# A hybrid transformer block: two attentions, gated mix, squared-ReLU feed-forward

A Trainium2 kernel in Tile, and a series of changes to it. Each change is traced through the code, then its result is given.

The kernel runs one transformer block over 1024 tokens: two attention branches, a sigmoid-gated mix, an output projection with residual, and a squared-ReLU feed-forward. Most operands are split into a float32r high part and a remainder, and `mm3` adds three TensorE matmuls into PSUM for each product. Both feed-forward layers combine quadrant products: the first layer stores activations to DRAM tiles `ud[f]`, and the second accumulates seven products in `R[1]` to `R[7]` over eight chunks in the order of `ORDER`, while a tail handles the last chunk of `CHUNKS` with plain matmuls. Tagged pools with fixed `bufs` hold the working tiles; a slot is taken at a tile's first write and freed after its last reader. The code is traced under `tc.manual_schedule()`, and waits between engines come from the recorded tile accesses.

## The inputs

The reference program's inputs, by name, type and shape:

~~~text
x: float32 [1, 1024, 1024]
norm_mix_pre: float32 [1024]
w_in: float32 [1024, 5152]
b_gate: float32 [2048]
mla_q_norm: float32 [512]
mla_w_uq: float32 [512, 768]
mla_kv_norm: float32 [256]
mla_w_ukv: float32 [256, 1024]
w_o_a: float32 [256, 1024]
w_o_b: float32 [512, 1024]
w_out: float32 [1024, 1024]
norm_mix_post: float32 [1024]
norm_mlp_pre: float32 [1024]
w_ff1: float32 [1024, 4096]
w_ff2: float32 [4096, 1024]
norm_mlp_post: float32 [1024]
~~~

## The kernel

This version passes the check below. Parts that the changes do not touch are left out, as marked.

~~~python
from contextlib import ExitStack
import numpy as np
import concourse.bass as bass
import concourse.tile as tile
from concourse import mybir
from concourse.masks import make_identity
from concourse._compat import with_exitstack
F32 = mybir.dt.float32
F32R = mybir.dt.float32r
AF = mybir.ActivationFunctionType
ALU = mybir.AluOpType
AX = mybir.AxisListType
P = 128
S = 1024
D = 1024
KT = D // P
TT = S // P
EPS = 1e-6
BIG = 3.0e38
NEG = -1.0e30
HA = 64
NJ = 4
NQK = 384
QR, KVR, ROPE = 512, 256, 32
BH, BQK, BV = 8, 96, 64
A_SCALE = HA ** -0.5
B_SCALE = BQK ** -0.5
DFF = 4096
def f32(ap):
    return ap.bitcast(F32)
class Filler:
    def __init__(self, gen):
        self.gen, self.credit = gen, 0.0
    def run(self, ns):
        self.credit += ns
        while self.credit > 0 and self.gen is not None:
            try:
                self.credit -= next(self.gen)
            except StopIteration:
                self.gen = None
    def unit(self):
        while self.gen is not None:
            try:
                if next(self.gen) == 0:
                    break
            except StopIteration:
                self.gen = None
        self.credit = 0.0
@with_exitstack
def tile_hybrid_block(ctx: ExitStack, tc: tile.TileContext, a: dict):
    nc = tc.nc
    V, C, G, PE, SP = nc.vector, nc.scalar, nc.gpsimd, nc.tensor, nc.sync
    def pool(stack, name, side="left", **kw):
        return stack.enter_context(tc.tile_pool(name=name, bufs=1, side=side, reuse_waits="tile", **kw))
    def psum_pool(stack, name):
        return stack.enter_context(tc.tile_pool(name=name, bufs=1, space=bass.MemoryType.PSUM, reuse_waits="tile"))
    ctx.enter_context(tc.manual_schedule())
    const = pool(ctx, "const")
    dram = ctx.enter_context(tc.tile_pool(name="dram", bufs=1, space=bass.MemoryType.DRAM))
    zg = [dram.tile([P, S], F32, name=f"zg{i}") for i in range(2 * KT)]
    hd = [dram.tile([P, D], F32, name=f"hd{i}") for i in range(TT)]
    ud = [dram.tile([P, S], F32, name=f"ud{i}") for i in range(DFF // P)]
    st_ps = ExitStack()
    ps = [psum_pool(st_ps, "psA")]
    def wide(name, tag="w", bufs=1):
        return ps[0].tile([P, 1024], F32, tag=tag, name=name, bufs=bufs)
    nbank = [3]
    def bank(name, tag="n", bufs=None):
        return ps[0].tile([P, 512], F32, tag=tag, name=name, bufs=bufs or nbank[0])
    def split(hi, lo, src, sub=None):
        C.copy(hi, src)
        (sub or V).tensor_sub(lo, src, f32(hi))
    def mm3(out, lhs, rhs, first, last):
        (lh, ll), (rh, rl) = lhs, rhs
        PE.matmul(out, lh, rh, start=first, stop=False)
        PE.matmul(out, lh, rl, start=False, stop=False)
        PE.matmul(out, ll, rh, start=False, stop=last)
    gpre = const.tile([P, KT], F32, name="gpre")
    SP.dma_start(gpre, a["g_pre"])
    ident = const.tile([P, P], F32, name="ident")
    make_identity(nc, ident)
    mhalf = const.tile([P, TT], F32, name="mhalf")
    G.memset(mhalf, -0.5)
    bgate = const.tile([P, 2 * KT], F32, name="bgate")
    r = const.tile([P, TT], F32, name="r")
    rr = const.tile([P, TT], F32, name="rr")
    r1 = const.tile([P, TT], F32, name="r1")
    r2 = const.tile([P, TT], F32, name="r2")
    def rsqrt(out, v):
        G.tensor_tensor(out, v, mhalf[:, :v.shape[1]], op=ALU.pow)
    st_oA, st_oB = ExitStack(), ExitStack()
    oA_pool = pool(st_oA, "oA", "right")
    oA = oA_pool.tile([P, 2, S], F32, name="oA")
    rbc = oA_pool.tile([P, S], F32, name="rbc")
    st_xT = ExitStack()
    xT_pool = pool(st_xT, "xT", "right")
    xh = [xT_pool.tile([P, S], F32R, name=f"xh{k}") for k in range(KT)]
    xl = [xT_pool.tile([P, S], F32R, name=f"xl{k}") for k in range(KT)]
    st_w = ExitStack()
    pw = pool(st_w, "pw")
    def fetch(src, rp=pw, bufs=3):
        raw = rp.tile([P, 1024], F32, tag="raw", name="raw", bufs=bufs)
        m = src.shape[-1]
        SP.dma_start(raw[:, :m], src)
        return raw[:, :m]
    def parts(raw, tag="W", size=768, bufs=8, sub=G):
        m = raw.shape[-1]
        hi = pw.tile([P, size], F32R, tag=tag, name=f"{tag}h", bufs=bufs)
        lo = pw.tile([P, size], F32R, tag=tag, name=f"{tag}l", bufs=bufs)
        split(hi[:, :m], lo[:, :m], raw, sub)
        return hi, lo
    def parts_g(raw, sub=G):
        return parts(raw, "wg", 1024, 4, sub)
    class Weight:
        def __init__(self, src, step):
            n = src.shape[-1]
            self.step, self.per = step, (768 // step) * step
            self.src = [src[:, c:min(c + self.per, n)] for c in range(0, n, self.per)]
            self.raw, self.chunks = [], []
        def fetch(self, n=1, **kw):
            for _ in range(n):
                if len(self.raw) < len(self.src):
                    self.raw.append(fetch(self.src[len(self.raw)], **kw))
        def split(self, n=1, sub=G):
            for _ in range(n):
                if len(self.chunks) < len(self.src):
                    if len(self.raw) == len(self.chunks):
                        self.fetch()
                    self.chunks.append(parts(self.raw[len(self.chunks)], sub=sub))
        def __call__(self, i, w=None, o=0):
            c, j = divmod(i * self.step, self.per)
            return tuple(t[:, j + o:j + o + (w or self.step)] for t in self.chunks[c])
    st0 = ExitStack()
    p0 = pool(st0, "p0")
    ss = const.tile([P, TT], F32, name="ss")
# ... lines 136 to 142 left out
    xrow = [fetch(a["x"][t * P:(t + 1) * P, :], p0, 20) for t in range(TT)]
    SP.dma_start(bgate, a["b_gate"])
    for k in range(KT):
        if k % 2 == 0:
# ... lines 147 to 167 left out
    ca = pa.tile([P, TT, 16], F32, name="ca")
    sa = pa.tile([P, TT, 16], F32, name="sa")
    madd = pa.tile([P, 256], F32, name="madd")
    m01 = pa.tile([P, 512], F32, name="m01")
    padd = pa.tile([P, P], F32, name="padd")
    p01 = pa.tile([P, P], F32, name="p01")
    SP.dma_start(ca, a["cos_a"])
    SP.dma_start(sa, a["sin_a"])
    SP.dma_start(madd, a["band_add"])
    SP.dma_start(m01, a["band_01"])
    SP.dma_start(padd, a["par_add"])
    SP.dma_start(p01, a["par_01"])
    def tokens(ap, g, b):
        if g == 0:
            return ap[:, b * P:(b + 1) * P]
        d = 4 if g == 1 else 8
        v = ap.rearrange("p (i d) -> p d i", d=d)
        if g == 1:
            return v[:, b // 2, (b % 2) * P:(b % 2 + 1) * P]
        return v[:, b, :]
    QT = pa.tile([HA + 1, 3, S], F32, name="QT")
    KTt = pa.tile([HA + 1, 3, S], F32, name="KTt")
    def rope_a(t, pp):
        tk = pa.tile([P, NQK], F32, tag="tok", name="tok", bufs=3)
        C.activation(tk, pp[:, :NQK], AF.Copy, scale=r[:, t:t + 1])
        v = tk.rearrange("p (h d) -> p h d", d=HA)
        t1 = pa.tile([P, 6, 16], F32, tag="rt", name="rt1", bufs=2)
        t2 = pa.tile([P, 6, 16], F32, tag="rt2", name="rt2", bufs=2)
        bc = lambda x: x.unsqueeze(1).to_broadcast([P, 6, x.shape[-1]])
        V.tensor_mul(t1, v[:, :, 0:16], bc(ca[:, t, :]))
        V.tensor_mul(t2[:, :, 0:8], v[:, :, 8:16], bc(sa[:, t, 0:8]))
        V.tensor_mul(t2[:, :, 8:16], v[:, :, 0:8], bc(sa[:, t, 8:16]))
        V.tensor_add(v[:, :, 0:16], t1, t2)
        return tk
    def turn_a(t, tk):
        tok = slice(t * P, (t + 1) * P)
        pt = bank("ps_qkT")
        for i in range(3):
            PE.transpose(pt[:, i * P:(i + 1) * P], tk[:, i * P:(i + 1) * P], ident)
        pv = pt[:, :3 * P].rearrange("p (h t) -> p h t", h=3)
        C.copy(QT[0:HA, :, tok], pv[0:HA])
        V.tensor_copy(KTt[0:HA, :, tok], pv[HA:P])
    chores = []
# ... lines 211 to 225 left out
    def proj_v(g, w, after=None):
        for b in range(TT):
            if b % 2 == 0:
                vtile = pa.tile([P, 2, 384], F32, tag="v", name=f"v_{g}_{b}", bufs=12)
# ... lines 230 to 241 left out
    def gate_steps():
# ... lines 243 to 246 left out
        for n in range(2 * KT):
# ... lines 248 to 253 left out
            for hf in range(2):
# ... lines 255 to 266 left out
                z = zp[0].tile([P, 512], F32, tag="pA", name="z", bufs=zp[1])
                V.tensor_mul(z, pp, rbc[:, tok])
                SP.dma_start(zg[n][:, tok], z)
                yield 651 if hf == 0 else 0
    gates = Filler(gate_steps())
    mg = pa.tile([P, 3, TT], F32, name="mg")
    def band(b, n):
        return (64 if b == 0 else 0), (192 if b == n - 1 else 256)
    def other(ap, g, b):
        n = TT if g == 0 else 2
        bb = b if g == 0 else b % 2
        lo, hi = band(bb, n)
        t0 = bb * P - 64 + lo
        if g == 0:
            return ap[:, t0:t0 + hi - lo]
        return ap.rearrange("p (i d) -> p d i", d=4)[:, b // 2, t0:t0 + hi - lo]
    def rounded(g):
        qh = pa.tile([HA, S], F32R, tag="qh", name="qh", bufs=1)
        kh = pa.tile([HA, S], F32R, tag="kh", name="kh", bufs=1)
        V.tensor_copy(qh, QT[0:HA, g, :])
        C.copy(kh, KTt[0:HA, g, :])
        return qh, kh
    def maxima(g, b0, qh, kh):
# ... lines 290 to 301 left out
        for b, dst, mask, m in todo:
            junk = pa.tile([P, 256], F32, tag="junk", name="junk", bufs=1)
            V.tensor_tensor_reduce(out=junk[:, :m], in0=dst, in1=mask, scale=1.0, scalar=-BIG,
                                   op0=ALU.add, op1=ALU.max, accum_out=mg[:, g, b:b + 1])
    def shift_a(g):
        row = QT[HA:HA + 1, 0, :]
        for hf in range(2):
# ... lines 309 to 313 left out
            if g == 0:
                C.copy(row[:, hf * 512:hf * 512 + 512], src)
            else:
                d = 4 if g == 1 else 8
                mine = row.rearrange("p (i d) -> p i d", d=d)[:, :, hf * d // 2:(hf + 1) * d // 2]
                V.tensor_max(mine, src.rearrange("p (d i) -> p i d", d=d // 2), mine)
        if g == 2:
            C.copy(QT[HA:HA + 1, 1, :], row)
            V.tensor_copy(QT[HA:HA + 1, 2, :], row)
    def attend_a(j):
# ... lines 324 to 337 left out
        def pv(g, b, rhs, out, bk):
            lhsT = vt[g, b // 2][:, b % 2, pr * 192 + e * 64:pr * 192 + e * 64 + P]
            PE.matmul(out, lhsT, rhs, start=bk not in seen, stop=False, skip_group_check=True)
            seen.add(bk)
        def scores(g, b0):
            pq = bank("ps_sA")
            pt = pa.tile([P, 512], F32, tag="pA", name="pA", bufs=4)
# ... lines 345 to 398 left out
        mine, its = (slice(0, 64), slice(64, 128)) if e == 0 else (slice(64, 128), slice(0, 64))
        C.copy(oA[mine, pr], po[mine])
        if e == 0:
            Lp[0] = pw.tile([P, 1024], F32, tag="raw", name="Lp", bufs=3)
        V.tensor_copy(Lp[0][mine], po[its])
        if e == 1:
            L = Lp[0]
            def norm(c):
                V.reciprocal(L[:, c:c + 256], L[:, c:c + 256])
                V.tensor_mul(oA[:, pr, c:c + 256], oA[:, pr, c:c + 256], L[:, c:c + 256])
            chores.extend(lambda c=c: norm(c) for c in range(0, S, 256))
    Lp = [None]
    wv1 = Weight(a["w_v"][1], 256)
# ... lines 412 to 431 left out
    for g in (1, 2):
# ... lines 433 to 435 left out
        t_ = pa.tile([P, TT], F32, name=f"r_g{g}")
# ... lines 437 to 466 left out
    kvh = pkv.tile([P, 2, S], F32R, name="kvh")
    kvl = pkv.tile([P, 2, S], F32R, name="kvl")
    Qtok = pb.tile([P, TT, BH * BQK], F32, name="Qtok")
    kpe = pb.tile([P, TT, ROPE], F32, name="kpe")
    st1 = ExitStack()
    p1 = pool(st1, "p1")
    cb = p1.tile([P, TT, 32], F32, name="cb")
    sb = p1.tile([P, TT, 32], F32, name="sb")
    SP.dma_start(cb, a["cos_b"])
    SP.dma_start(sb, a["sin_b"])
    qh = p1.tile([P, 4, S], F32R, name="qh")
    ql = p1.tile([P, 4, S], F32R, name="ql")
    gq = p1.tile([P, QR], F32, name="gq")
    gkv = p1.tile([P, KVR], F32, name="gkv")
    SP.dma_start(gq, a["g_q"].partition_broadcast(P))
    SP.dma_start(gkv, a["g_kv"].partition_broadcast(P))
    def rope_b(v, c, s, n):
        t1 = p1.tile([P, n, 32], F32, tag="rb", name="rb1", bufs=2)
        t2 = p1.tile([P, n, 32], F32, tag="rc", name="rb2", bufs=2)
        V.tensor_mul(t1, v, c)
        V.tensor_mul(t2[:, :, 0:16], v[:, :, 16:32], s[:, :, 0:16])
        V.tensor_mul(t2[:, :, 16:32], v[:, :, 0:16], s[:, :, 16:32])
        V.tensor_add(v, t1, t2)
    def low_rank(parts, rank, gain, dh, dl, extra=0):
        nb = rank // P
        late = []
        def turn(t, qn):
            tok = slice(t * P, (t + 1) * P)
            pt = bank("ps_lrT")
            for i in range(nb):
                PE.transpose(pt[:, i * P:(i + 1) * P], qn[:, i * P:(i + 1) * P], ident)
            split(dh[:, :, tok], dl[:, :, tok], pt[:, :rank].rearrange("p (k t) -> p k t", k=nb))
        for t in range(TT):
# ... lines 500 to 504 left out
            qn = p1.tile([P, QR], F32, tag="qn", name="qn", bufs=3)
            fac = p1.tile([P, 2], F32, tag="fac", name="fac", bufs=3)
# ... lines 507 to 517 left out
            if len(late) > 1:
                turn(*late.pop(0))
        return lambda: turn(*late.pop(0))
    zp[:] = p1, 2
    wq0 = Weight(a["w_q"][:, :3072], 256)
# ... lines 523 to 533 left out
    def w_half(i):
        return lambda k: wq0(2 * k + i) if k < 6 else tuple(t[:, (2 * k + i - 12) * 256:][:, :256] for t in wq1)
    gates.unit()
    gates.unit()
# ... lines 538 to 546 left out
    def up_q(t):
        tok = slice(t * P, (t + 1) * P)
        for c in range(2):
            pp = bank("ps_uq", "d")
            for k in range(4):
                mm3(pp[:, :384], (qh[:, k, tok], ql[:, k, tok]), wuq(k, 384, c * 384), k == 0, k == 3)
            C.copy(Qtok[:, t, c * 384:(c + 1) * 384], pp[:, :384])
        bc = lambda x: x[:, t, :].unsqueeze(1).to_broadcast([P, BH, 32])
        rope_b(Qtok[:, t, :].rearrange("p (h d) -> p h d", d=BQK)[:, :, 64:96], bc(cb), bc(sb), BH)
    for t in range(TT):
# ... lines 557 to 560 left out
    NR = BQK + 1
    KTh = [pk_.tile([NR, S], F32R, name=f"KTh{i}") for i in range(3)]
    KTl = [pk_.tile([NR, S], F32R, name=f"KTl{i}") for i in range(3)]
    QTh = [pk_.tile([NR, S], F32R, name=f"QTh{i}") for i in range(2)]
    QTl = [pk_.tile([NR, S], F32R, name=f"QTl{i}") for i in range(2)]
# ... lines 566 to 578 left out
        def take(e):
            i = (2 * pr + e) % 3
            split(KTh[i][0:64, tok], KTl[i][0:64, tok], pp[e * 64:e * 64 + 64])
        return take
    def queries_b(h, hf):
        e = h % 2
        tok = slice(hf * 512, hf * 512 + 512)
        pq = bank("ps_qB", "d")
        for t in range(4):
            PE.transpose(pq[0:BQK, t * P:(t + 1) * P], Qtok[:, hf * 4 + t, h * BQK:(h + 1) * BQK], ident)
        split(QTh[e][0:BQK, tok], QTl[e][0:BQK, tok], pq[0:BQK])
    mx = {}
    def max_b(h, t):
        if t == 0:
            mx[h] = pk_.tile([P, 2, TT], F32, tag="mx", name="mx", bufs=2)
# ... lines 594 to 600 left out
    def shift_b(h, hf):
        pq = bank("ps_mBT", "d")
        for t in range(4):
            PE.transpose(pq[0:NR, t * P:(t + 1) * P], mx[h][:, 0, hf * 4 + t:hf * 4 + t + 1].to_broadcast([P, NR]), ident)
        C.copy(QTh[h % 2][96:97, hf * 512:hf * 512 + 512], pq[96:97])
    take = [keys_b(0, hf, "n") for hf in range(2)]
    toks = [slice(hf * 512, hf * 512 + 512) for hf in range(2)]
# ... lines 608 to 611 left out
    for hf in range(2):
        C.copy(KTh[0][64:96, toks[hf]], pks[hf][0:ROPE])
        take[hf](0)
    for hf in range(2):
# ... lines 616 to 639 left out
    oB = oB_pool.tile([P, 4, S], F32, name="oB")
    stM = ExitStack()
    pm_ = pool(stM, "pm")
    def values_b(bt, b):
# ... lines 644 to 648 left out
        for u in range(2):
            vtile = pm_.tile([P, 2, 192], F32R, tag="vB", name=f"vB_{bt}_{b}_{u}", bufs=24)
# ... lines 651 to 656 left out
    def scores_b(h, b, hf, on_act):
# ... lines 658 to 660 left out
        pf = pm_.tile([P, 512], F32, tag="pf", name="pf", bufs=2)
        ph = pm_.tile([P, 512], F32R, tag="ph", name="ph", bufs=4)
        pl = pm_.tile([P, 512], F32R, tag="pl", name="pl", bufs=4)
        C.activation(pf, pq, AF.Exp, scale=B_SCALE)
        if on_act:
            C.copy(ph, pf)
        else:
            V.tensor_copy(ph, pf)
        G.tensor_sub(pl, pf, f32(ph))
        return ph, pl
    def end_b(h, hf, po):
        c = slice(hf * 512, hf * 512 + 512)
        mine, its = (slice(0, 64), slice(64, 128)) if h % 2 == 0 else (slice(64, 128), slice(0, 64))
        if h % 2 == 0 and hf == 0:
            LpB[h // 2] = pw.tile([P, 1024], F32, tag="raw", name="LpB", bufs=3)
        C.copy(oB[mine, h // 2, c], po[mine])
        V.tensor_copy(LpB[h // 2][mine, c], po[its])
    def norm_b(pr, c, n=P, rows=slice(0, P)):
        c = slice(c * n, c * n + n)
        V.reciprocal(LpB[pr][rows, c], LpB[pr][rows, c])
        if rows.stop == P:
            V.tensor_mul(oB[:, pr, c], oB[:, pr, c], LpB[pr][:, c])
    LpB, pos = {}, {}
    late = []
    def values_times(h, b, hf, ph, pl):
        if b == 0:
            pos[h, hf] = bank("ps_oB", "o", 2)
        o = slice((h % 2) * 64, (h % 2) * 64 + P)
        vtile = vB[h // 2, b]
        mm3(pos[h, hf], (vtile[:, 0, o], vtile[:, 1, o]), (ph, pl), b == 0, b == TT - 1)
        if b == TT - 1:
            end_b(h, hf, pos[h, hf])
    w_o = []
    oh, ol = {}, {}
    def parts_out(i, src, hi, lo):
        oh[i], ol[i] = hi, lo
        split(hi, lo, src)
    def halves_out(i, src):
        for hf in range(2):
            hi, lo = [pw.tile([P, 768], F32R, tag="W", name="ohw", bufs=8)[:, :512] for _ in range(2)]
            parts_out((i, hf), src[:, hf * 512:hf * 512 + 512], hi, lo)
    def wg_out(i, steps):
        wg = [pw.tile([P, 1024], F32R, tag="wg", name="ohg", bufs=4) for _ in range(2)]
        steps.append(lambda: parts_out(2 + i, oB[:, i], *wg))
    for h in range(BH):
        odd = h % 2
        side = [[] for _ in range(2 * TT)]
        first = 6 if odd else 3
        if h + 1 < BH:
            for hf in range(2):
                if odd:
                    side[2 * hf].append(lambda hf=hf: take.__setitem__(hf, keys_b((h + 1) // 2, hf)))
                    for e in range(2):
                        side[2 * hf + e].append(lambda hf=hf, e=e: take[hf](e))
                side[3 * odd + hf].append(lambda hf=hf: queries_b(h + 1, hf))
                side[(14 if odd else 12) + hf].append(lambda hf=hf: shift_b(h + 1, hf))
            for t in range(TT):
                side[first + t].append(lambda t=t: max_b(h + 1, t))
        else:
            wg_out(1, side[6])
            side[11].append(lambda: halves_out(4, oB[:, 2]))
            side[0].append(lambda: w_o.append(fetch(a["w_o"][0])))
            side[3].append(lambda: w_o.append(parts(w_o.pop())))
            side[4].append(lambda: w_o.append(fetch(a["w_o"][1])))
            side[13].append(lambda: w_o.append(parts(w_o.pop())))
            for c in range(TT):
                side[3 + c + c // 3].append(lambda c=c: norm_b(3, c, rows=slice(0, 64)))
        if h == 5:
            wg_out(0, side[5])
        if h == 6:
            for i in range(2):
                side[2 * i].append(lambda i=i: parts_out(i, oA[:, i], kvh[:, i], kvl[:, i]))
        if h == 0:
            for b in range(TT):
                side[b].append(lambda b=b: values_b(0, b))
        if h == 2:
            for b in range(TT):
                side[2 * b + 1].append(lambda b=b: values_b(1, b))
        if h > 1:
            if not odd:
                for c in range(5):
                    side[11 + c].append(lambda c=c: norm_b(h // 2 - 1, c))
            else:
                for c in range(5, TT):
                    side[(c - 4 if h == 7 else c + 8)].append(lambda c=c: norm_b((h - 2) // 2, c))
        for i in range(2 * TT):
            b, hf = divmod(i, 2)
# ... lines 748 to 767 left out
    last_h = pg.tile([P, S], F32R, name="last_h")
    last_l = pg.tile([P, S], F32R, name="last_l")
    oh[5], ol[5] = last_h, last_l
    def signal(f, hf):
        tok = slice(hf * 512, hf * 512 + 512)
        sg = []
        for i in range(2):
            s_ = pg.tile([P, 512], F32, tag="sg", name="sg", bufs=12)
            SP.dma_start(s_, zg[2 * f + i][:, tok])
            sg.append(s_)
        return sg
    def sigmoids(f):
        for hf in range(2):
            for i, s_ in enumerate(sgs[f, hf]):
                C.activation(s_, s_, AF.Sigmoid, bias=bgate[:, i * KT + f:i * KT + f + 1])
    def parts_w(raw):
        hi, lo = [pg.tile([P, 768], F32R, tag="wo", name="wog", bufs=4) for _ in range(2)]
        split(hi, lo, raw, G)
        return hi, lo
# ... lines 787 to 795 left out
    acth = act_pool.tile([P, KT, S], F32R, name="acth")
    actl = act_pool.tile([P, KT, S], F32R, name="actl")
    st_wo = ExitStack()
    pwo = pool(st_wo, "pwo", "right")
    def parts_o(raw, p, bufs, sub=G):
        hi = p.tile([P, 1024], F32R, tag="wo", name="woh", bufs=bufs)
        lo = p.tile([P, 1024], F32R, tag="wo", name="wol", bufs=bufs)
        split(hi, lo, raw, sub)
        return [(hi[:, :512], lo[:, :512]), (hi[:, 512:], lo[:, 512:])]
    def product(pp, f, hf, ks, w, first, last):
        tok = slice(hf * 512, hf * 512 + 512)
        for k in ks:
            c = slice(k * P, (k + 1) * P)
            o = (oh[k, hf], ol[k, hf]) if k == 4 else (oh[k][:, tok], ol[k][:, tok])
            mm3(pp, (w[0][:, c], w[1][:, c]), o, k == first, k == last)
    def mix(f, hf, pa_, pb_):
        tok = slice(hf * 512, hf * 512 + 512)
        sg = sgs.pop((f, hf))
        for i, pp in enumerate((pa_, pb_)):
            V.tensor_mul(sg[i], pp, sg[i])
        V.tensor_add(sg[0], sg[0], sg[1])
        C.copy(acth[:, f, tok], sg[0])
        G.tensor_sub(actl[:, f, tok], sg[0], f32(acth[:, f, tok]))
    wo = []
    pend = []
    def finish(f, w, pp):
        for hf in range(2):
            product(pp[hf][1], f, hf, range(5, 6), w, 2, 5)
            mix(f, hf, *pp[hf])
# ... lines 825 to 855 left out
    st_q = ExitStack()
    pq_ = pool(st_q, "pq")
    gain = pq_.tile([P, D], F32, name="gain")
    SP.dma_start(gain, a["g_mlp"].partition_broadcast(P))
    HD, HF = KT // 2, DFF // 2 // P
    NOP = 17
    def fetch_f(src, p=None, tag="raw", bufs=4):
        raw = (p or pq_).tile([P, 1024], F32, tag=tag, name="raw_f", bufs=bufs)
        SP.dma_start(raw, src)
        return raw
    def op_parts(src, sub=G):
        hi = pq_.tile([P, 512], F32R, tag="op", name="oph", bufs=NOP)
        lo = pq_.tile([P, 512], F32R, tag="op", name="opl", bufs=NOP)
        split(hi, lo, src, sub)
        return hi, lo
    stO = ExitStack()
    po_ = pool(stO, "po")
    gpost = po_.tile([P, D], F32, name="gpost")
    sq = const.tile([P, 4, TT], F32, name="sq")
    SP.dma_start(gpost, a["g_post"].partition_broadcast(P))
    h1 = [po_.tile([P, 512], F32, name=f"h1_{t}") for t in range(TT)]
    wo1 = []
    xts = {}
    def out_mm(nh, t, w):
        tok = slice(t * P, (t + 1) * P)
        pp = bank("ps_mix", "n", 4)
        for k in range(KT):
            mm3(pp, (acth[:, k, tok], actl[:, k, tok]), w[k], k == 0, k == KT - 1)
        return pp
    def mean_rsqrt(out, i, t):
        s1 = slice(t, t + 1)
        V.tensor_scalar(sq[:, i, s1], sq[:, i, s1], 1.0 / D, EPS, op0=ALU.mult, op1=ALU.add)
        rsqrt(out[:, s1], sq[:, i, s1])
    def junk():
        return po_.tile([P, D], F32, tag="junk", name="junk2")
    def residual(t, pp, eng):
        s1 = slice(t, t + 1)
        o = po_.tile([P, 512], F32, tag="o2", name="o2", bufs=1)
# ... lines 894 to 897 left out
        C.activation(junk(), xts[t], AF.Square, accum_out=sq[:, 2, s1])
        SP.dma_start(hd[t], xts[t])
    def norm_h(t):
        V.scalar_tensor_tensor(xts[t], xts[t], r2[:, t:t + 1], gain, op0=ALU.mult, op1=ALU.mult)
    def turn_h(t, xt):
        pt = wide("ps_hT", bufs=2)
        for k in range(KT):
            PE.transpose(pt[:, k * P:(k + 1) * P], xt[:, k * P:(k + 1) * P], ident)
        return pt.rearrange("p (k t) -> p k t", k=KT)
    def keep(t, src, k0=0):
        tok = slice(t * P, (t + 1) * P)
        C.copy(acth[:, k0:, tok], src[:, k0:])
        return lambda: V.tensor_sub(actl[:, k0:, tok], src[:, k0:], f32(acth[:, k0:, tok]))
    for t in range(TT):
        pp = out_mm(0, t, wo)
        if t == TT - 1:
            for i in range(2):
                wo1 += parts_o(fetch_o[i], pwo, 8, V)
        C.copy(h1[t], pp)
        C.activation(pp, pp, AF.Square, accum_out=sq[:, 0, t:t + 1])
        if t in (1, 3):
# ... lines 919 to 923 left out
    def fetch_x(t):
        xts[t] = fetch_f(a["x"][t * P:(t + 1) * P, :], tag="x")
    raw1, ops1, s1s = {}, {}, {}
    nz = [4]
    late1 = {}
    def fetch_w1(f):
        raw1[f] = fetch_f(a["w_ff1"][f])
    def parts_x(f):
        ops1["a11", f] = op_parts(raw1[f][:, :512])
        ops1["a12", f] = op_parts(raw1[f][:, 512:])
    def times(out, w, b, first, last):
        for k in range(HD):
            c = slice(k * P, (k + 1) * P)
            (wh, wl), (bh, bl) = w, b(k)
            PE.matmul(out, wh[:, c], bh, start=first and k == 0, stop=False, skip_group_check=True)
            PE.matmul(out, wh[:, c], bl, start=False, stop=False, skip_group_check=True)
            PE.matmul(out, wl[:, c], bh, start=False, stop=k == HD - 1, skip_group_check=True)
    def half(i, j):
        tok = slice(j * 512, j * 512 + 512)
        return lambda k: (acth[:, i * HD + k, tok], actl[:, i * HD + k, tok])
    def tmp(tag="tS", bufs=8):
        return pw_.tile([P, 512], F32, tag=tag, name=tag, bufs=bufs)
    def work():
        return tmp("wk", 7)
    def act_tile():
        return pq_.tile([P, 512], F32, tag="uo", name="uo", bufs=4)
    def relu2(f, j, z):
        o = act_tile()
        V.scalar_tensor_tensor(o, z, 0.0, z, op0=ALU.max, op1=ALU.mult)
        SP.dma_start(ud[f][:, j * 512:j * 512 + 512], o)
    def p1_1(f):
        pa_ = bank("ps_z1", "n", nz[0])
        times(pa_, ops1.pop(("a11", f)), half(0, 0), True, True)
        s1s[f] = [pa_]
    def take_1(f):
        s1s[f].append(work())
        C.copy(s1s[f][1], s1s[f][0])
    def p2_1(f):
        pa_ = s1s[f][0]
        times(pa_, ops1.pop(("a12", f)), half(1, 0), False, True)
    def out_1(f):
        o = act_tile()
        C.activation(o, s1s[f][0], AF.Relu)
        def square():
            V.tensor_mul(o, o, o)
            SP.dma_start(ud[f][:, :512], o)
        return square
    def sums_1(f, new=tmp):
        (a11, _), (a21, a22) = raw_1(f), raw_1(f + HF)
        sa, sb_ = new(), new()
        V.tensor_add(sa, a21, a22)
        V.tensor_sub(sb_, sa, a11)
        return sa, sb_
    def raw_1(f):
        return raw1[f][:, :512], raw1[f][:, 512:]
    def parts_1(f, x):
        (a11, a12), (a21, a22) = raw_1(f), raw_1(f + HF)
        if x:
            ops1["a11", f] = op_parts(a11)
        s1, s2 = sums_1(f)
        yield
        ops1["s2", f] = op_parts(s2)
        ops1["s1", f] = op_parts(s1)
        yield
        if x:
            ops1["a12", f] = op_parts(a12)
        yield from parts_1b(f, s2)
    def parts_1b(f, s2):
        (a11, a12), (a21, a22) = raw_1(f), raw_1(f + HF)
        s3, s4 = tmp(), tmp()
        V.tensor_sub(s3, a11, a21)
        V.tensor_sub(s4, a12, s2)
        yield
        ops1["s3", f] = op_parts(s3)
        ops1["s4", f] = op_parts(s4)
        yield
        ops1["a22", f] = op_parts(a22)
        yield
    def unit_y(f, x=None):
        g = f + HF
        if x:
            p1_1(f)
            take_1(f)
        pa_, s1 = s1s[f]
        pb_, pc_ = bank("ps_zb", "b", 3), bank("ps_zc", "c", 3)
        times(pb_, ops1.pop(("s2", f)), tT(0), True, True)
        u2 = work()
        V.tensor_add(u2, s1, pb_)
        yield
        times(pc_, ops1.pop(("s1", f)), half(0, 1), True, True)
        s15 = work()
        V.tensor_add(s15, s1, pc_)
        if x:
            p2_1(f)
            out_1(f)()
        yield
        times(pb_, ops1.pop(("s3", f)), tT(1), False, True)
        V.tensor_add(s15, s15, pb_)
        relu2(g, 1, s15)
        yield
        times(pc_, ops1.pop(("s4", f)), half(1, 1), False, True)
        V.tensor_add(u2, u2, pc_)
        relu2(f, 1, u2)
        yield
        times(pb_, ops1.pop(("a22", f)), tT(2), False, True)
        V.tensor_add(s1, s1, pb_)
        relu2(g, 0, s1)
        yield
    sq4 = lambda x: x.rearrange("p (k t) -> p k t", k=HD)
    def whole_b(b, i):
        tk = slice(b * P, (b + 1) * P)
        r_ = sq4(tmp())
        G.tensor_add(r_, f32(acth[:, i * HD:(i + 1) * HD, tk]), f32(actl[:, i * HD:(i + 1) * HD, tk]))
        return r_
    def copy_12(src):
        t3 = sq4(tmp())
        C.copy(t3, src[:, :HD])
        return t3
    def spread(t, src, t3, r11, r21):
        b = t - HD
        tk, tok = slice(b * P, (b + 1) * P), slice(t * P, (t + 1) * P)
        p22 = src[:, HD:]
        t1, t2 = [sq4(tmp()) for _ in range(2)]
        V.tensor_sub(t1, t3, r11)
        V.tensor_sub(t2, p22, t1)
        V.tensor_sub(t3, p22, t3)
        G.tensor_sub(r21, r21, t2)
        again = [whole_b(b + 1, 0)] if b + 1 < HD else []
        for s_, hi, lo, eng in ((t2, Th[0][:, :, tk], Tl[0][:, :, tk], V), (t1, acth[:, :HD, tok], actl[:, :HD, tok], V),
                                (t3, Th[1][:, :, tk], Tl[1][:, :, tk], V), (r21, Th[2][:, :, tk], Tl[2][:, :, tk], G)):
            split(hi, lo, s_, eng)
        return again + [whole_b(b + 1, 1)] if again else None
    def tT(i):
        return lambda k: (Th[i][:, k], Tl[i][:, k])
    fetch_x(0)
    pps, turned, outs = {}, {}, []
    fill = [(p1_1, 0, 1), (p1_1, 2, 3), (p2_1, 0, 1), (p2_1, 2, 3)]
    for t in range(TT + 4):
        if t + 1 < TT:
            fetch_x(t + 1)
        if t < TT:
            pps[t] = out_mm(1, t, wo1)
            C.activation(junk()[:, :512], pps[t], AF.Square, accum_out=sq[:, 1, t:t + 1])
            V.tensor_add(sq[:, 0, t:t + 1], sq[:, 0, t:t + 1], sq[:, 1, t:t + 1])
            mean_rsqrt(r1, 0, t)
        else:
            do, *fs = fill[t - TT]
            for f in fs:
                do(f)
        low = None
        if 3 <= t < TT + 3:
            src = turn_h(t - 3, xts.pop(t - 3))
            turned[t - 3] = src
            if t > TT and t - 3 > HD + 1:
                b12.append(copy_12(src))
            low = keep(t - 3, src, 0 if t - 3 < HD else HD)
        loads = 3 <= t < 7
        if loads:
            parts_x(t - 3)
        if 1 <= t <= TT:
            residual(t - 1, pps.pop(t - 1), V if loads else G)
        if low and t < TT:
            low()
        if t == TT:
            stO.close()
            st_wo.close()
            st_T = ExitStack()
            pT_ = pool(st_T, "pT", "right")
            Th = [pT_.tile([P, HD, 512], F32R, name=f"Th{i}") for i in range(3)]
            Tl = [pT_.tile([P, HD, 512], F32R, name=f"Tl{i}") for i in range(3)]
            st_w2 = ExitStack()
            pw_ = pool(st_w2, "pw2")
            again = [whole_b(0, i) for i in range(2)]
            b12 = [copy_12(turned[HD])]
            b12.append(copy_12(turned[HD + 1]))
        if TT <= t < TT + 2:
            take_1(2 * (t - TT))
            take_1(2 * (t - TT) + 1)
        if 2 <= t < TT + 2:
            norm_h(t - 2)
        if 1 <= t <= TT:
            mean_rsqrt(r2, 2, t - 1)
        if low and t == TT:
            low()
        if TT <= t:
            if t == TT + 3:
                outs = [out_1(f) for f in range(4)]
            again = spread(t - 4, turned.pop(t - 4), b12.pop(0), *again)
            if t == TT:
                s1, s2 = sums_1(0, work)
                ops1["s2", 0] = op_parts(s2)
                ops1["s1", 0] = op_parts(s1)
            if low and t > TT:
                low()
            for out in outs:
                out()
            outs = []
            if t == TT + 3:
                for _ in parts_1b(0, sums_1(0)[1]):
                    pass
        if 2 <= t < 6:
            fetch_w1(t - 2)
        if 6 <= t < 10:
            fetch_w1((0, HF, 1, 1 + HF)[t - 6])
    SP.dma_start(gain, a["g_last"].partition_broadcast(P))
    CHUNKS = [[0]] + [[c, c + 1] for c in range(1, HF - 1, 2)] + [[HF - 1]]
    NCH = len(CHUNKS) - 1
    ru, rw, ts, tt = {}, {}, {}, {}
    ops2 = {}
    def fetch_2(c, i):
        if i < 2 * len(CHUNKS[c]):
            f = CHUNKS[c][i // 2] + (i % 2) * HF
            even = c % 2 == 0
            ru[c, i] = fetch_f(ud[f], *((pq_, "x") if even else (p2_, "ru")))
            rw[c, i] = fetch_f(a["w_ff2"][f * P:(f + 1) * P, :], *((pq_, "raw") if even else (p2_, "rw")))
    ORDER = (1, 6, 5, 2, 3, 7, 4)
    def parts_2(c, n, p):
        (a11, a21), (a12, a22) = [(r_[:, :512], r_[:, 512:]) for r_ in (ru[c, 2 * p], ru[c, 2 * p + 1])]
        (b11, b12), (b21, b22) = [(r_[:, :512], r_[:, 512:]) for r_ in (rw[c, 2 * p], rw[c, 2 * p + 1])]
        if n == 6:
            ts[c, p], tt[c, p] = [tmp(), tmp()], [work(), work()]
        if n == 1:
            return a11, b11
# ... lines 1147 to 1166 left out
    NOW = 10
    steps2 = [(c, n) for c in range(NCH) for n in ORDER]
    def ready_2(i):
# ... lines 1170 to 1173 left out
        src = [parts_2(c, n, p) for p in range(len(CHUNKS[c]))]
        right = (pq_, "op", NOP) if c == 0 and n in (1, 6) else (p2_, "opw", NOW)
        todo = []
        for p in range(len(src)):
            for x, (q, tag, bufs), eng in zip(src[p], ((pq_, "op", NOP), right), (V, G)):
                hi = q.tile([P, 512], F32R, tag=tag, name="oph", bufs=bufs)
                lo = q.tile([P, 512], F32R, tag=tag, name="opl", bufs=bufs)
                C.copy(hi, x)
                todo.append((eng, hi, lo, x))
            ops2[c, n, p] = [(t_[1], t_[2]) for t_ in todo[-2:]]
# ... lines 1184 to 1208 left out
    R1, R5, R6 = [p2_.tile([P, HD, 512], F32, name=f"R{i}") for i in (1, 5, 6)]
    R23, R47 = [p2_.tile([P, HD, D], F32, name=f"R{i}") for i in (23, 47)]
    R = {1: R1, 5: R5, 6: R6, 2: R23[:, :, :512], 3: R23[:, :, 512:], 4: R47[:, :, :512], 7: R47[:, :, 512:]}
# ... lines 1212 to 1222 left out
    sf = const.tile([P, 3, TT], F32, name="sf")
    hres = {}
    def end_sum(t, y, h=None):
        j = p2_.tile([P, D], F32, tag="junk", name="j2")
        c = slice(0, D) if h is None else slice(h * 512, h * 512 + 512)
        C.activation(j[:, c], y[:, c], AF.Square, accum_out=sf[:, h or 0, t:t + 1])
    def end_scale(t):
        s1 = slice(t, t + 1)
        if t == TT - 1:
            V.tensor_add(sf[:, 0, s1], sf[:, 0, s1], sf[:, 1, s1])
        V.tensor_scalar(sf[:, 0, s1], sf[:, 0, s1], 1.0 / D, EPS, op0=ALU.mult, op1=ALU.add)
        rsqrt(sf[:, 2, s1], sf[:, 0, s1])
    def end_norm(t, c):
        y = ys[t]
        V.scalar_tensor_tensor(y[:, c], y[:, c], sf[:, 2, t:t + 1], gain[:, c], op0=ALU.mult, op1=ALU.mult)
    def end_store(t, c, eng):
        y = ys[t]
        eng.tensor_add(y[:, c], y[:, c], hres[t][:, c])
        SP.dma_start(a["out"][t * P:(t + 1) * P, c], y[:, c])
    def both(eng, x, y):
        eng.tensor_add(x, x, y)
    uo, wo2 = {}, {}
    def parts_u(c, j):
        n = slice(j * 512, j * 512 + 512)
        uo[j] = [op_parts(ru[c, i][:, n], V) for i in range(2)]
    def parts_w2(c):
        for i in range(2):
            for nh in range(2):
                x = rw[c, i][:, nh * 512:nh * 512 + 512]
                hi, lo = [p2_.tile([P, 512], F32R, tag="opw", name="oph", bufs=NOW) for _ in range(2)]
                split(hi, lo, x, G)
                wo2[i, nh] = hi, lo
    for i, (c, n) in enumerate(steps2):
# ... lines 1256 to 1258 left out
        next(more)
        for j in range(2):
            py = wide("ps_y", bufs=4)
            for b in (2 * j, 2 * j + 1):
                product_2(c, n, b, py)
            py2 = py.rearrange("p (b c) -> p b c", b=2)
            acc = R[n][:, 2 * j:2 * j + 2]
            if c:
                V.tensor_add(acc, acc, py2)
            elif j:
                V.tensor_copy(acc, py2)
            else:
                C.copy(acc, py2)
            next(more, None)
        if k < 4:
            fetch_2(c + 1, k)
        if last:
            if n == 1:
                both(G, R[2], R[1])
            if n == 6:
                both(V, R[6], R[1])
            if n == 5:
                G.tensor_sub(R[4], R[4], R[5])
                both(V, R[6], R[5])
                both(V, R[3], R[6])
            if n == 2:
                both(V, R[7], R[6])
            if n == 7:
                parts_w2(NCH)
            if n == 4:
                parts_u(NCH, 0)
                parts_u(NCH, 1)
                both(G, R[4], R[7])
            if n in (7, 4):
                for t in range(4) if n == 7 else range(4, TT):
                    hres[t] = fetch_f(hd[t], *((pq_, "x" if t < 2 else "raw") if t < 4 else (p2_, "ru")))
    whole, halves = slice(0, D), [slice(0, 512), slice(512, D)]
    ys = [R23[:, b] for b in range(HD)] + [R47[:, b] for b in range(HD)]
    for t in range(TT):
        if t:
            end_scale(t - 1)
        col = slice(t % HD * P, t % HD * P + P)
        py = wide("ps_y", bufs=4)
        for nh in range(2):
            ns = slice(nh * 512, nh * 512 + 512)
            for i in range(2):
                uh, ul = uo[t // HD][i]
                mm3(py[:, ns], (uh[:, col], ul[:, col]), wo2[i, nh], i == 0, i == 1)
        if t < TT - 1:
            V.tensor_add(ys[t], ys[t], py)
            end_sum(t, ys[t])
        else:
            for nh in range(2):
                V.tensor_add(ys[t][:, halves[nh]], ys[t][:, halves[nh]], py[:, halves[nh]])
                end_sum(t, ys[t], nh)
# ... lines 1314 to 1324 left out
def _tables():
    pos = np.arange(S, dtype=np.float32)
    def cs(theta, rot):
        half = rot // 2
        inv = np.float32(theta) ** (-(np.arange(half, dtype=np.float32) * np.float32(2.0) / np.float32(rot)))
        ang = (pos[:, None] * inv.astype(np.float32)[None, :]).astype(np.float64)
        c, s = np.cos(ang).astype(np.float32), np.sin(ang).astype(np.float32)
        lay = lambda x: np.ascontiguousarray(x.reshape(TT, P, rot).transpose(1, 0, 2))
        return lay(np.concatenate([c, c], 1)), lay(np.concatenate([-s, s], 1))
    ca, sa = cs(500000.0, 16)
# ... lines 1335 to 1339 left out
    return {
        "cos_a": ca, "sin_a": sa, "cos_b": cb, "sin_b": sb,
        "band_add": np.where(band, f(0), f(NEG)).astype(f),
        "band_01": np.tile(band.astype(f), (1, 2)),
# ... lines 1344 to 1346 left out
def _kmajor(w, n):
    k, m = w.shape
    return np.ascontiguousarray(w.reshape(k // P, P, m // n, n).transpose(2, 1, 0, 3).reshape(m // n, P, (k // P) * n))
def _layout(i):
    x = i["x"][0]
    w_in = i["w_in"]
    col = lambda v: np.ascontiguousarray(v.reshape(-1, P).T)
    qk = w_in[:, :1536].reshape(D, 2, 12, HA)
    w_qk = np.stack([_kmajor(np.concatenate([qk[:, s, h] for h in (j, j + 4, j + 8) for s in (0, 1)], 1), NQK)[0]
# ... lines 1356 to 1376 left out
def kernel(**inputs):
# ... lines 1378 to 1381 left out
    for name, v in _layout({k: np.asarray(v) for k, v in inputs.items()}).items():
        arrays[f"in_{name}"] = v
        aps[name] = nc.dram_tensor(f"in_{name}", v.shape, mybir.dt.from_np(v.dtype), kind="ExternalInput").ap()
    aps["out"] = nc.dram_tensor("out_0", (S, D), F32, kind="ExternalOutput").ap()
# ... lines 1386 to 1390 left out
~~~

## The check

Each version is built for the chip and then run in the instruction-level simulator with its race detector on. The run must end, and the outputs must be finite and agree with the reference within bounds. A version can fail by a data race (a PSUM bank conflict among them), a semaphore race, a deadlock, NaN or inf, wrong values, a read of memory that it has not written, or a refusal by the build. The simulator fills memory that was never written with NaN and refuses most reads of bytes that still belong to an earlier tile. Tile gives a tile its slot at its first write; tiles of one tag take their slots in the order in which the code first writes them, while other ready work may be reordered; a deadlock over slots is found when the kernel is built.

## Change 1, to the kernel above

~~~diff
--- before.py
+++ after.py
@@ -945,10 +945,8 @@
         return pw_.tile([P, 512], F32, tag=tag, name=tag, bufs=bufs)
     def work():
         return tmp("wk", 7)
-    def act_tile():
-        return pq_.tile([P, 512], F32, tag="uo", name="uo", bufs=4)
     def relu2(f, j, z):
-        o = act_tile()
+        o = pq_.tile([P, 512], F32, tag="uo", name="uo", bufs=4)
         V.scalar_tensor_tensor(o, z, 0.0, z, op0=ALU.max, op1=ALU.mult)
         SP.dma_start(ud[f][:, j * 512:j * 512 + 512], o)
     def p1_1(f):
@@ -962,12 +960,9 @@
         pa_ = s1s[f][0]
         times(pa_, ops1.pop(("a12", f)), half(1, 0), False, True)
     def out_1(f):
-        o = act_tile()
-        C.activation(o, s1s[f][0], AF.Relu)
-        def square():
-            V.tensor_mul(o, o, o)
-            SP.dma_start(ud[f][:, :512], o)
-        return square
+        z = work()
+        C.copy(z, s1s[f][0])
+        relu2(f, 0, z)
     def sums_1(f, new=tmp):
         (a11, _), (a21, a22) = raw_1(f), raw_1(f + HF)
         sa, sb_ = new(), new()
@@ -1015,7 +1010,7 @@
         V.tensor_add(s15, s1, pc_)
         if x:
             p2_1(f)
-            out_1(f)()
+            out_1(f)
         yield
         times(pb_, ops1.pop(("s3", f)), tT(1), False, True)
         V.tensor_add(s15, s15, pb_)
@@ -1106,8 +1101,6 @@
         if low and t == TT:
             low()
         if TT <= t:
-            if t == TT + 3:
-                outs = [out_1(f) for f in range(4)]
             again = spread(t - 4, turned.pop(t - 4), b12.pop(0), *again)
             if t == TT:
                 s1, s2 = sums_1(0, work)
@@ -1115,9 +1108,9 @@
                 ops1["s1", 0] = op_parts(s1)
             if low and t > TT:
                 low()
-            for out in outs:
-                out()
-            outs = []
+            if t == TT + 3:
+                for f in range(4):
+                    out_1(f)
             if t == TT + 3:
                 for _ in parts_1b(0, sums_1(0)[1]):
                     pass
@@ -1278,17 +1271,16 @@
             if n == 6:
                 both(V, R[6], R[1])
             if n == 5:
-                G.tensor_sub(R[4], R[4], R[5])
-                both(V, R[6], R[5])
+                both(G, R[3], R[5])
                 both(V, R[3], R[6])
-            if n == 2:
                 both(V, R[7], R[6])
             if n == 7:
                 parts_w2(NCH)
             if n == 4:
                 parts_u(NCH, 0)
                 parts_u(NCH, 1)
-                both(G, R[4], R[7])
+                both(V, R[4], R[7])
+                both(V, R[7], R[5])
             if n in (7, 4):
                 for t in range(4) if n == 7 else range(4, TT):
                     hres[t] = fetch_f(hd[t], *((pq_, "x" if t < 2 else "raw") if t < 4 else (p2_, "ru")))
~~~

out_1 now copies its PSUM sum to a work() tile and calls relu2 at once, after spread, and the last chunk's R[3], R[4], R[6] and R[7] additions are rearranged. Two things are to be checked: whether R[3], R[4] and R[7] end with the same sums of products, and whether the "wk" tiles out_1 adds find slots beside the live s1s[f][1] tiles.

At n == 5 of the last chunk `R[6]` is products 6 and 1. `both(G, R[3], R[5])` and `both(V, R[3], R[6])` put 5, 6 and 1 into `R[3]`, and `both(V, R[7], R[6])` puts 6 and 1 into `R[7]`; products 3 and 7 accumulate at their own steps. At n == 4 `R[4]` has product 4 and takes 1, 6 and 7 from `R[7]`, after which `R[7]` takes 5. `R[3]` ends with 1, 3, 5, 6, `R[4]` with 1, 4, 6, 7, and `R[7]` with 1, 5, 6, 7. These are the old sums.

Tag "wk" has seven slots. Four hold `s1s[0][1]` to `s1s[3][1]`; the two tiles of `sums_1(0, work)` are read by `op_parts` at t == TT. Three slots remain for four z tiles.

Each z has one reader, the `relu2` written right after its copy. The fourth copy waits for the first `relu2`, which follows spread's VectorE work; the ScalarE copies that work needs precede every copy of out_1. In the x branch of `unit_y`, z joins `s1`, `u2` and `s15` of its unit, four of seven, and its `relu2` again follows at once. These waits point backwards, and max(z, 0) times z is the squared ReLU.

Verdict: it passes the check.

Result: the version passed the check.

## Change 2, on top of change 1

~~~diff
--- before.py
+++ after.py
@@ -962,7 +962,7 @@
     def out_1(f):
         z = work()
         C.copy(z, s1s[f][0])
-        relu2(f, 0, z)
+        return lambda: relu2(f, 0, z)
     def sums_1(f, new=tmp):
         (a11, _), (a21, a22) = raw_1(f), raw_1(f + HF)
         sa, sb_ = new(), new()
@@ -1010,7 +1010,7 @@
         V.tensor_add(s15, s1, pc_)
         if x:
             p2_1(f)
-            out_1(f)
+            out_1(f)()
         yield
         times(pb_, ops1.pop(("s3", f)), tT(1), False, True)
         V.tensor_add(s15, s15, pb_)
@@ -1101,6 +1101,8 @@
         if low and t == TT:
             low()
         if TT <= t:
+            if t == TT + 3:
+                outs = [out_1(f) for f in range(4)]
             again = spread(t - 4, turned.pop(t - 4), b12.pop(0), *again)
             if t == TT:
                 s1, s2 = sums_1(0, work)
@@ -1108,9 +1110,9 @@
                 ops1["s1", 0] = op_parts(s1)
             if low and t > TT:
                 low()
-            if t == TT + 3:
-                for f in range(4):
-                    out_1(f)
+            for out in outs:
+                out()
+            outs = []
             if t == TT + 3:
                 for _ in parts_1b(0, sums_1(0)[1]):
                     pass
~~~

out_1 now copies to its work() tile and returns relu2 as a closure; at t == TT + 3 four copies precede spread and the four relu2 calls follow it. Two things are to be checked: whether every "wk" tile gets a slot without waiting on an instruction queued behind its own copy, and whether each closure's relu2 reads its own f and z.

Tag "wk" has `bufs=7`. `take_1` fills four slots at t == TT and TT + 1 with `s1s[0][1]` to `s1s[3][1]`, which `unit_y` reads after this loop; the two tiles of `sums_1(0, work)` have had their `op_parts` readers. Three slots are left. At t == TT + 3 the list runs `C.copy(z, s1s[f][0])` four times, and z of f = 0, 1 and 2 take them.

The fourth copy needs z of f = 0 released, so it waits for that tile's `relu2` on VectorE. That call is written after `spread`, behind its split subtractions `(sub or V).tensor_sub(lo, src, f32(hi))`. Those need `C.copy(hi, src)` of the same split, which stands on ScalarE behind the fourth copy. The Trainium skill (PSUM — Partial Sum Buffer) states that both queues are strict FIFO, and `tc.manual_schedule()` is taken, by its name, to keep the written order. Fourth copy, `relu2`, subtraction, split copy and back to the fourth copy: the circle is closed.

Each call of out_1 has its own f and z, so the closures bind properly. The slot circle alone is a deadlock.

Verdict: it deadlocks.

Result: the version deadlocked.

~~~text
DeadlockException: Deadlock detected!
Tile wk_9920 (needed by I-9921, InstTensorCopy from kernel.py::964) is waiting for a slot of tag 'wk' (without tag= or offset=, a tile's tag is its name) of pool 'pw2' (bufs=7); all of that tag's slots are held by wk_9731, wk_9733, wk_9809, wk_9811, wk_9914, wk_9916, wk_9918.
If the tiles on a line above must be live at the same time, raise bufs= for their tag or give some of them another tag.
  line 1380, in kernel: with tile.TileContext(nc) as tc:
~~~

## Change 3, to the kernel above

~~~diff
--- before.py
+++ after.py
@@ -1278,17 +1278,16 @@
             if n == 6:
                 both(V, R[6], R[1])
             if n == 5:
-                G.tensor_sub(R[4], R[4], R[5])
-                both(V, R[6], R[5])
+                both(G, R[3], R[5])
                 both(V, R[3], R[6])
-            if n == 2:
                 both(V, R[7], R[6])
             if n == 7:
                 parts_w2(NCH)
             if n == 4:
                 parts_u(NCH, 0)
                 parts_u(NCH, 1)
-                both(G, R[4], R[7])
+                both(V, R[4], R[7])
+                both(V, R[7], R[5])
             if n in (7, 4):
                 for t in range(4) if n == 7 else range(4, TT):
                     hres[t] = fetch_f(hd[t], *((pq_, "x" if t < 2 else "raw") if t < 4 else (p2_, "ru")))
~~~

The last chunk's combination is rewritten: R[5] goes into R[3] and R[7] directly instead of through R[6], R[4] no longer subtracts it, and R[7] takes R[6] at n == 5. Two things are to be checked: whether R[3], R[4] and R[7] end with the same sums of products, and whether R[4] reads R[7] after its n == 7 product and before R[5] is added.

Call the sum that `R[n]` accumulates over the chunks product n. At n == 6 `both(V, R[6], R[1])` makes `R[6]` products 6 and 1. At n == 5 `R[3]` takes product 5 from `R[5]` on GpSimd and then 6 and 1 from `R[6]` on VectorE; the two writes of `R[3]` are ordered by its access history. `R[7]` takes 6 and 1 in the same step. Step n == 3 accumulates product 3, n == 7 product 7 and n == 4 product 4. `R[3]` ends with 1, 3, 5 and 6.

`ORDER` ends in 7, 4, so the accumulation of product 7, `V.tensor_add(acc, acc, py2)`, is written before the n == 4 step. There `both(V, R[4], R[7])` reads 1, 6 and 7, and `both(V, R[7], R[5])` follows on the same engine, its write tracked against that read. `R[4]` ends with 1, 4, 6 and 7 and needs no subtraction.

After n == 5 of the last chunk the remaining steps accumulate into `R[2]`, `R[3]`, `R[7]` and `R[4]`, so `R[5]` is still product 5. `R[7]` ends with 1, 5, 6 and 7, each once.

Verdict: it passes the check.

Result: the version passed the check.

## Change 4, on top of change 3

~~~diff
--- before.py
+++ after.py
@@ -962,12 +962,9 @@
         pa_ = s1s[f][0]
         times(pa_, ops1.pop(("a12", f)), half(1, 0), False, True)
     def out_1(f):
-        o = act_tile()
-        C.activation(o, s1s[f][0], AF.Relu)
-        def square():
-            V.tensor_mul(o, o, o)
-            SP.dma_start(ud[f][:, :512], o)
-        return square
+        z = work()
+        C.copy(z, s1s[f][0])
+        return lambda: relu2(f, 0, z)
     def sums_1(f, new=tmp):
         (a11, _), (a21, a22) = raw_1(f), raw_1(f + HF)
         sa, sb_ = new(), new()
~~~

out_1 now copies its PSUM sum into a work() tile and returns a closure calling relu2, where it applied Relu into an act_tile and returned a squaring closure. Two things are to be checked: whether the four copies issued before spread at t == TT + 3 can all get "wk" slots while s1s[f][1] tiles are live, and whether relu2 stores the same values to ud[f][:, :512].

At t == TT + 3 `outs = [out_1(f) for f in range(4)]` stands before `spread`, and `out()` stands after it. With the new body the list issues four `C.copy(z, s1s[f][0])`, each writing a fresh "wk" tile. The tag has seven slots. `take_1` holds four of them for `s1s[0][1]` to `s1s[3][1]`, whose reader is `unit_y` after the loop, so three copies find slots.

The fourth copy waits until z of f = 0 has been read by its `relu2`. That VectorE instruction is written after spread's `split` subtractions, and each subtraction reads the `hi` that a ScalarE `C.copy(hi, src)` in `spread` writes. Those ScalarE copies stand behind the blocked fourth copy. `tc.manual_schedule()` is taken, by its name, to keep the written order, and the Trainium skill (PSUM — Partial Sum Buffer) gives ScalarE and VectorE strict FIFO queues, so neither engine can step past its head.

On values, max(z, 0) times z equals the squared ReLU, and j = 0 selects columns 0 to 511, so the second place holds. The seven held slots and this circle leave a deadlock.

Verdict: it deadlocks.

Result: the version deadlocked.

~~~text
DeadlockException: Deadlock detected!
Tile wk_9920 (needed by I-9921, InstTensorCopy from kernel.py::966) is waiting for a slot of tag 'wk' (without tag= or offset=, a tile's tag is its name) of pool 'pw2' (bufs=7); all of that tag's slots are held by wk_9731, wk_9733, wk_9809, wk_9811, wk_9914, wk_9916, wk_9918.
If the tiles on a line above must be live at the same time, raise bufs= for their tag or give some of them another tag.
  line 1382, in kernel: with tile.TileContext(nc) as tc:
~~~

## Change 5, on top of change 3

~~~diff
--- before.py
+++ after.py
@@ -1286,8 +1286,7 @@
             if n == 4:
                 parts_u(NCH, 0)
                 parts_u(NCH, 1)
-                both(V, R[4], R[7])
-                both(V, R[7], R[5])
+                both(G, R[4], R[7])
             if n in (7, 4):
                 for t in range(4) if n == 7 else range(4, TT):
                     hres[t] = fetch_f(hd[t], *((pq_, "x" if t < 2 else "raw") if t < 4 else (p2_, "ru")))
~~~

In the last chunk's n == 4 step, the addition of R[7] into R[4] moves from VectorE to GpSimd, and the addition of R[5] into R[7] is removed. Two things are to be checked: whether R[7] holds every product its output quadrant needs when the tail reads it through ys, and whether R[4] has its last product before GpSimd adds R[7].

The output quadrant in `R[7]` needs products 1, 5, 6 and 7, where product n is the sum that `R[n]` accumulates over the chunks. In the version it starts from, `R[6]` is products 6 and 1 when `both(V, R[7], R[6])` runs at n == 5; product 5 enters `R[3]` there, not `R[6]`. Step n == 7 adds product 7. `R[7]` therefore holds 1, 6 and 7 at n == 4, and the removed `both(V, R[7], R[5])` was the line that brought product 5. The tail reads `R47` through `ys[4]` to `ys[7]` and adds the plain products of chunk `NCH`, then `hres` after the norm, so product 5 stays missing from `R[7]`.

For `R[4]`, the n == 4 loop over j writes both halves with `V.tensor_add(acc, acc, py2)` ahead of `both(G, R[4], R[7])`. GpSimd's read waits for those writes, and `R[4]` ends correctly with 1, 4, 6 and 7.

Columns 512 to 1023 of the last 512 rows lack a whole product, and `end_sum` also squares those short values into the scale of each such row. The output is wrong.

Verdict: it gives wrong values.

Result: the version gave wrong values.

~~~text
output 0 (1, 1024, 1024): relative error 3.729e-01 (under 2e-2 is asked for); farthest at (0, 629, 1017): 3.8947088718414307 for -1.944190502166748
~~~

## Change 6, to the kernel above

~~~diff
--- before.py
+++ after.py
@@ -1015,7 +1015,7 @@
         V.tensor_add(s15, s1, pc_)
         if x:
             p2_1(f)
-            out_1(f)()
+            out_1(f)
         yield
         times(pb_, ops1.pop(("s3", f)), tT(1), False, True)
         V.tensor_add(s15, s15, pb_)
~~~

In unit_y's x branch, out_1(f) is still called, but the function it returns is no longer called. Two things are to be checked: whether ud[f][:, :512] is written for every f before fetch_2 reads it, and whether the "uo" tile that out_1 fills holds the finished activation without the returned function.

`out_1` itself issues only `C.activation(o, s1s[f][0], AF.Relu)`. The store `SP.dma_start(ud[f][:, :512], o)` sits inside `square`, the function it returns. For f = 0 to 3 the token loop calls that function through `out()`. For f = 4 `s1s[f]` comes from the `p1_1(f)` of the x branch, so that unit passes through the changed line, and its `square` is discarded.

The remaining stores of that unit are `relu2(g, 1, s15)`, `relu2(f, 1, u2)` and `relu2(g, 0, s1)`. The one on `ud[f]` has j = 1 and covers columns 512 to 1023. `CHUNKS[2]` is [3, 4], so `fetch_2(2, 2)` computes f = 4 and loads all of `ud[4]`, whose first 512 columns were never stored. The simulator filled them with NaN.

The "uo" tile holds the ReLU without its square, since `V.tensor_mul(o, o, o)` is in `square` too. That second fault reaches no output, because the tile is never stored. The never-written half of `ud[4]` is what the load meets.

Verdict: it produces NaN or inf.

Result: the version produced NaN or inf.

~~~text
NonfiniteError: ud4_90 has 65536 nan elements, 50%
~~~
